# A change to a kernel

A Trainium2 kernel in Tile. Each change is traced through the code before it is run; then its result is given, and at the end why.

## The inputs

From the reference program:

~~~python
D_MODEL = 1024
BATCH = 1
SEQ = 2048
DEPTH = 1
ATTN_HEADS = 8
HEAD_DIM = 64
ATTN_WIDTH = ATTN_HEADS * HEAD_DIM
GMLP_GROUPS = 4
GMLP_GROUP_DIM = 128
GMLP_WIDTH = GMLP_GROUPS * GMLP_GROUP_DIM
MIX_WIDTH = ATTN_WIDTH + GMLP_WIDTH
IN_WIDTH = 3 * ATTN_WIDTH + 2 * GMLP_WIDTH
CHUNK = 128
WINDOW_DILATIONS = ((128, 1), (512, 4), (2048, 16))
BLOCK = 128
D_FF = 4 * D_MODEL
EPS = 1e-6
kernel_name = "hybrid_dilated_attn_gmlp_block"
_first_inputs = setup_inputs
_narrow_inputs = setup_inputs
_drawn_inputs = setup_inputs
def setup_inputs(seed: int = 0) -> dict:
    key = jax.random.key(seed)
    ks = jax.random.split(key, 16)
    f32 = jnp.float32
    def nrm(k, shape, scale):
        return jax.random.normal(k, shape, f32) * scale
    L = DEPTH
    return {
        "x": jax.random.normal(ks[0], (BATCH, SEQ, D_MODEL), f32),
        "norm1_g": 1.0 + nrm(ks[1], (L, D_MODEL), 0.02),
        "w_in": nrm(ks[2], (L, D_MODEL, IN_WIDTH), D_MODEL ** -0.5),
        "q_norm_g": 1.0 + nrm(ks[3], (L, HEAD_DIM), 0.02),
        "k_norm_g": 1.0 + nrm(ks[4], (L, HEAD_DIM), 0.02),
        "ln_v_g": 1.0 + nrm(ks[5], (L, GMLP_GROUPS, GMLP_GROUP_DIM), 0.02),
        "ln_v_b": nrm(ks[6], (L, GMLP_GROUPS, GMLP_GROUP_DIM), 0.02),
        "w_spatial": nrm(ks[7], (L, GMLP_GROUPS, CHUNK, CHUNK), CHUNK ** -0.5),
        "b_spatial": 1.0 + nrm(ks[8], (L, GMLP_GROUPS, CHUNK), 0.1),
        "attn_out_g": 1.0 + nrm(ks[9], (L, ATTN_WIDTH), 0.02),
        "gmlp_out_g": 1.0 + nrm(ks[10], (L, GMLP_WIDTH), 0.02),
        "w_out": nrm(ks[11], (L, MIX_WIDTH, D_MODEL), MIX_WIDTH ** -0.5),
        "norm2_g": 1.0 + nrm(ks[12], (L, D_MODEL), 0.02),
        "w_ff1": nrm(ks[13], (L, D_MODEL, D_FF), D_MODEL ** -0.5),
        "w_ff2": nrm(ks[14], (L, D_FF, D_MODEL), D_FF ** -0.5),
    }
def setup_inputs(seed=0):
    import zlib
    import numpy as np
    out = dict(_first_inputs(seed))
    spreads = {}
    factors = {'q_norm_g': 4.551,
     'k_norm_g': 5.818,
     'ln_v_g': 8.0,
     'ln_v_b': 8.0,
     'attn_out_g': 5.419,
     'gmlp_out_g': 5.092,
     'norm2_g': 3.817}
    for name, (base, spread) in spreads.items():
        noise = np.random.default_rng([zlib.crc32(name.encode()), seed]).standard_normal(out[name].shape)
        drawn = base * np.exp(spread * noise) if base else spread * noise
        out[name] = __import__('jax').numpy.asarray(drawn.astype(out[name].dtype))
    for name, factor in factors.items():
        out[name] = (out[name] * factor).astype(out[name].dtype)
    return out
def setup_inputs(seed=0):
    out = dict(_narrow_inputs(seed))
    wider = {'ln_v_g': 4.29, 'ln_v_b': 4.1, 'b_spatial': 3.53, 'attn_out_g': 3.97, 'gmlp_out_g': 3.99}
    for name, times in wider.items():
        mean = out[name].mean()
        out[name] = (mean + times * (out[name] - mean)).astype(out[name].dtype)
    return out
def setup_inputs(seed=0):
    import zlib
    import numpy as np
    out = dict(_drawn_inputs(seed))
    spreads = {}
    factors = {}
    for name, (base, spread) in spreads.items():
        noise = np.random.default_rng([zlib.crc32(name.encode()), seed]).standard_normal(out[name].shape)
        drawn = base * np.exp(spread * noise) if base else spread * noise
        out[name] = __import__('jax').numpy.asarray(drawn.astype(out[name].dtype))
    for name, factor in factors.items():
        out[name] = (out[name] * factor).astype(out[name].dtype)
    return out
~~~

## The kernel

This version passes the check below. Parts that the changes do not touch are left out, as marked.

~~~python
from contextlib import ExitStack
import concourse.bass as bass
import concourse.tile as tile
from concourse import mybir
from concourse.masks import make_identity
from concourse._compat import with_exitstack
F32 = mybir.dt.float32
F32R = mybir.dt.float32r
AF = mybir.ActivationFunctionType
ALU = mybir.AluOpType
AX = mybir.AxisListType
PSUM = bass.MemoryType.PSUM
DRAM = bass.MemoryType.DRAM
P = 128
S = 2048
D = 1024
H = 8
HD = 64
AW = H * HD
GW = 512
NG = 4
DFF = 4096
EPS = 1e-6
NT = S // P
# ... lines 25 to 35 stand in the diff
GEAT = 13
TML = 3
X0S = (-4, 9, 15, 20)
A0T, RTG = 1, ("m", "a", "rb")
WUL = (-2, -1, 2, 3, 7, 8, 13, 14)
# ... lines 41 to 64 left out
class Halves:
    def __init__(self, *tiles):
        self.tiles = [t.rearrange("p (k t) -> p k t", k=4) for t in tiles]
    def __getitem__(self, at):
        rows, k, cols = at
        if isinstance(k, slice):
            return self.tiles[k.start // 4][rows, :, cols]
        return self.tiles[k // 4][rows, k % 4, cols]
# ... lines 73 to 99 left out
):
# ... lines 101 to 103 left out
    w_in = w_in[0]
    w_out = w_out[0]
    w_ff1 = w_ff1[0]
    w_ff2 = w_ff2[0]
    out = out[0]
# ... lines 109 to 116 stand in the diff
    de_d = dram.tile([H, S], F32, name="de_d")
    ge_d = dram.tile([2, P, GW], F32, name="ge_d")
    at_d = dram.tile([AW, S], F32, name="at_d")
    x1_d = [dram.tile([512, D], F32, name=f"x1_d{b}") for b in range(S // 512)]
    A_OF = {1: ("11", "22", ALU.add), 2: ("21", "22", ALU.add), 3: ("11", None, None), 4: ("22", None, None),
# ... lines 122 to 124 left out
    C_OF = {1: (("11", ALU.add), ("22", ALU.add)), 2: (("21", ALU.add), ("22", ALU.subtract)),
            3: (("12", ALU.add), ("22", ALU.add)), 4: (("11", ALU.add), ("21", ALU.add)),
            5: (("11", ALU.subtract), ("12", ALU.add)), 6: (("22", ALU.add),), 7: (("11", ALU.add),)}
    h_d = [dram.tile([8, P, 4, 512], F32, name=f"h_d{b}") for b in range(2)]
# ... lines 129 to 138 left out
    def few(pool, n, tag, bufs=1, dtype=F32, fill=64):
        return pool.tile([P, fill // bufs], dtype, tag=tag, name=tag, bufs=bufs)[:, :n]
    def split_sb(dst_hi, dst_lo, raw, scale=None, on_pool=False):
        if on_pool and scale is not None:
            en.gpsimd.tensor_scalar(raw, raw, scale, None, ALU.mult)
            scale = None
        if scale is None:
            en.scalar.activation(dst_hi, raw, AF.Copy)
            (en.gpsimd if on_pool else en.vector).tensor_tensor(dst_lo, raw, f32(dst_hi), ALU.subtract)
        else:
            en.scalar.activation(dst_hi, raw, AF.Copy, scale=scale)
            en.vector.scalar_tensor_tensor(dst_lo, raw, scale, f32(dst_hi), ALU.mult, ALU.subtract)
    def split_ps(dst_hi, dst_lo, ps):
        en.scalar.activation(dst_hi, ps, AF.Copy)
        en.vector.tensor_tensor(dst_lo, ps, f32(dst_hi), ALU.subtract)
    def inv_rms(dst, ssq, n):
        en.vector.tensor_scalar(dst, ssq, 1.0 / n, EPS, ALU.mult, ALU.add)
        en.gpsimd.tensor_tensor(dst, dst, expo[: dst.shape[0], : dst.shape[1]], ALU.pow)
    def inv_rms_n(pool, dst, ssq, n, name):
        w = dst.shape[1]
# ... lines 159 to 161 left out
        en.scalar.activation(dst, v, AF.Sqrt)
        en.vector.reciprocal(dst, dst)
        en.vector.tensor_tensor(a, dst, dst, ALU.mult)
        en.vector.scalar_tensor_tensor(a, v, -0.5, a, ALU.mult, ALU.mult)
        en.vector.scalar_tensor_tensor(dst, a, 1.5, dst, ALU.add, ALU.mult)
    def gemm3(ps, pairs, by_pass=False):
        n = len(pairs)
        if by_pass:
            every = [(ah, bh) for ah, _, bh, _ in pairs]
            every += [p for ah, al, bh, bl in pairs for p in ((al, bh), (ah, bl))]
            for i, (a, b) in enumerate(every):
                en.tensor.matmul(ps, a, b, start=(i == 0), stop=(i == 3 * n - 1))
            return
        for i, (ah, al, bh, bl) in enumerate(pairs):
            en.tensor.matmul(ps, ah, bh, start=(i == 0), stop=False)
            en.tensor.matmul(ps, ah, bl, start=False, stop=False)
            en.tensor.matmul(ps, al, bh, start=False, stop=(i == n - 1))
    def load_x(t):
        xt = xrg_pool.tile([P, D], F32, tag="xt", name="xt", bufs=XRB)
        en.sync.dma_start(xt, x[t * P : (t + 1) * P, :])
        return xt
    def load_x_t(pool, pst, t, nxt=2, newton=False, tag="tr", xt=None, apart=False, into=None):
        if xt is None:
            xt = load_x(t)
        if into is None:
            xh = pool.tile([P, KD, P], F32R, tag="xh", name="xh", bufs=nxt)
            xl = pool.tile([P, KD, P], F32R, tag="xl", name="xl", bufs=nxt)
        else:
            xh, xl = into
# ... lines 191 to 200 left out
        transpose_split(pst, xt, xh, xl, tag)
# ... lines 202 to 205 left out
    def transpose_split(pst, src, dh, dl, tag="tr"):
# ... lines 207 to 212 left out
    def turn_h(pst, h, hT):
        hT3 = hT.rearrange("p (k t) -> p k t", k=KD)
        for k0 in (0, 4):
            ks = slice(k0, k0 + 4)
# ... lines 217 to 225 left out
        at = lambda name: half[int(name[0]) - 1, int(name[1]) - 1]
# ... lines 227 to 240 left out
    xrg = tc.tile_pool(name="xrg", bufs=1, side="right", reuse_waits="tile")
# ... lines 242 to 252 left out
    m16f = mk1[:, 0, 0:P].unsqueeze(1).broadcast_to([P, 4, P])
    def masks(m):
# ... lines 255 to 260 left out
        return mk[:, 0:256].unsqueeze(1).broadcast_to([P, 2, 256]), mk
# ... lines 262 to 264 left out
    def sweep1():
        if True:
            st, late = ExitStack(), ExitStack()
            wp = st.enter_context(tc.tile_pool(name="w1p", bufs=1, reuse_waits="tile"))
            xp = st.enter_context(tc.tile_pool(name="x1p", bufs=2, reuse_waits="tile"))
            pst = late.enter_context(tc.tile_pool(name="ps_t1", bufs=2, space=PSUM, side="right", reuse_waits="tile"))
            psm = st.enter_context(tc.tile_pool(name="ps_m1", bufs=4, space=PSUM, reuse_waits="tile"))
            pss = late.enter_context(tc.tile_pool(name="ps_s1", bufs=2, space=PSUM, side="right", reuse_waits="tile"))
            zh, zl = wg_tiles()
            wh = [zh] + [[wp.tile([P, AW], F32R, name=f"wh{c}_{k}") for k in range(KD)] for c in (1, 2)]
            wl = [zl] + [[wp.tile([P, AW], F32R, name=f"wl{c}_{k}") for k in range(KD)] for c in (1, 2)]
            vts = []
            for i in range(2):
                vt = wp.tile([P, H, VW], F32R, name=f"vt{i}")
                nc.gpsimd.memset(f32(vt[:, :, HD : HD + 2]), 1.0)
                vts.append(vt)
            gains = wp.tile([P, 32], F32, name="gains")
            gq, gqk = gains[:, 0:2], gains[:, 2:3]
            for half in range(2):
                rows = slice(half * HD, (half + 1) * HD)
                nc.scalar.dma_start(gq[rows, 0:1], q_norm_g[0].rearrange("(d o) -> d o", o=1))
                nc.scalar.dma_start(gq[rows, 1:2], k_norm_g[0].rearrange("(d o) -> d o", o=1))
            xs = [None] * NT
            en.pinned = PIN1
            xs[0], norm = load_x_t(xp, pst, 0, newton=True, apart=True, xt=x_0)
            with tc.tile_pool(name="stg", bufs=6, reuse_waits="tile") as stg:
                for c in range(3):
                    for k0 in range(0, KD, 2):
                        raw = stg.tile([P, 2, AW], F32, tag="wraw", name="wraw")
                        nc.sync.dma_start(
                            raw, w_in[k0 * P : (k0 + 2) * P, c * AW : (c + 1) * AW].rearrange("(k p) n -> p k n", p=P)
                        )
                        for k in (k0, k0 + 1):
                            split_sb(wh[c][k], wl[c][k], raw[:, k - k0, :], g1[:, k : k + 1], 8 * c + k in WP1)
                    if c == 0:
                        norm()
                        x_1 = load_x(1)
                        en.vector.scalar_tensor_tensor(gqk, gq[:, 0:1], HD ** -0.5, gq[:, 1:2], ALU.mult, ALU.mult)
# ... lines 303 to 305 left out
            sp = late.enter_context(tc.tile_pool(name="s1", bufs=2, side="right", reuse_waits="tile"))
            mrows = {}
            kring = sp.tile([P, NG, 1024], F32R, name="kring", bufs=1)
            def normed(ps, r):
                sq = sp.tile([P, AW], F32, tag="sq", name="sq", bufs=1)
                nc.scalar.activation(sq, ps, AF.Square, scale=r)
                ss = sp.tile([P, 2, H], F32, tag="qss", name="qss", bufs=4)
                nc.vector.tensor_reduce(ss[:, 0, :], sq.rearrange("p (h d) -> p h d", d=HD), axis=AX.X, op=ALU.add)
                inv_rms_n(sp, ss[:, 1, :], ss[:, 0, :], HD, "qnw")
                nc.vector.tensor_scalar(ss[:, 1, :], ss[:, 1, :], r, None, ALU.mult)
                qn = sp.tile([P, AW], F32, tag="qn", name="qn", bufs=2)
                nc.vector.tensor_tensor(
                    qn.rearrange("p (h d) -> p h d", d=HD),
                    ps.rearrange("p (h d) -> p h d", d=HD),
                    ss[:, 1, :].unsqueeze(2).broadcast_to([P, H, HD]),
                    ALU.mult,
                )
                return qn
            def transposed(qn, gain, hi, lo):
                pt = pst.tile([P, 4, P], F32, tag="tr", name="ps_tr")
                for j in range(4):
                    nc.tensor.transpose(pt[:, j, :], qn[:, j * P : (j + 1) * P], ident)
                if gain is None:
                    split_ps(hi, lo, pt)
                else:
# ... lines 331 to 353 stand in the diff
                    ps = pss.tile([P, 2, 256], F32, tag="sc", name="ps_sc")
                    for j, (qv, kv, mk, col) in enumerate(units[i : i + 2]):
                        order[0].matmul(ps[:, j, : mk.shape[1]], qv, kv, start=True, stop=True)
                    for j, (qv, kv, mk, col) in enumerate(units[i : i + 2]):
                        n = mk.shape[1]
                        jk = sp.tile([P, 256], F32, tag="jk", name="jk", bufs=1)
# ... lines 360 to 362 left out
            def max1(t, qhi):
                tg, pos = t % 4, t % 8
                m1 = few(sp, H, "m1", 2)
                units = []
                for h in (0, 2, 1, 3, 4, 6, 5, 7):
                    pr, hh = divmod(h, 2)
                    rows = slice(hh * HD, (hh + 1) * HD)
                    if t == 0:
                        kv, mk = kring[rows, pr, 0:P], mk_own
                    elif pos == 0:
                        kv, mk = kring[rows, pr, :].rearrange("p (b i) -> p b i", i=P)[:, 0::7, :], mk_op
                    else:
                        kv, mk = kring[rows, pr, (pos - 1) * P : (pos + 1) * P], mk_po
                    units.append((qhi[rows, pr, tg * P : (tg + 1) * P], kv, mk, h))
                maxima(m1, units)
                return m1
            def fold1(t, m1):
                pt = pst.tile([P, 4, P], F32, tag="tr", name="ps_tr")
                order[0].transpose(pt[:H, 0, :], m1, ident)
                if t % 4 == 0:
                    mrows[t // 4] = sp.tile([H, 512], F32, tag="mrow", name="mrow")
                order[1].tensor_copy(mrows[t // 4][:, t % 4 * P : (t % 4 + 1) * P], pt[:H, 0, :])
            def max4(G, m4, qhi, heads):
                half = G % 2
                units = []
                for h in heads:
                    pr, hh = divmod(h, 2)
                    rows = slice(hh * HD, (hh + 1) * HD)
                    for r in range(4):
                        if G == 0:
                            kv, mk = kring[rows, pr, r:512:4], mk_own
                        else:
                            kv, mk = kring[rows, pr, r::4], (mk_po if half == 1 else mk_op)
                        units.append((qhi[rows, pr, r::4], kv, mk, r * H + h))
                maxima(m4, units)
            def fold4(G, m4):
                pt = pst.tile([P, 4, P], F32, tag="tr", name="ps_tr")
                for r in range(4):
                    order[0].transpose(pt[:H, r, :], m4[:, r * H : (r + 1) * H], ident)
                mv = mrows[G].rearrange("p (i r) -> p r i", r=4)
                order[1].tensor_tensor(mv, pt[:H], mv, ALU.max)
# ... lines 404 to 410 stand in the diff
                G, tg = divmod(t, 4)
# ... lines 412 to 432 stand in the diff
                    fold1(t, los["m1"])
                    if tg == 3:
                        m4s[G] = sp.tile([P, 4 * H], F32, tag="m4", name="m4")
            def late4(t, n):
                G = t // 4 - 1
                if G < 0 or G not in m4s:
                    return
                tg = t % 4
                max4(G, m4s[G], qhis[G], range(tg * 2, tg * 2 + 2))
# ... lines 442 to 447 stand in the diff
                en.pinned = PINT if t < 1 else ()
                if 0 < t < NT - 1:
                    xs[t + 1] = load_x_t(xp, pst, t + 1, newton=True)
# ... lines 451 to 456 stand in the diff
                        xs[1] = load_x_t(xp, pst, 1, newton=True, xt=x_1)
# ... lines 458 to 472 stand in the diff
                late4(t, 2)
            behind(NT - 1, *last, 0)
# ... lines 475 to 482 stand in the diff
            behind(NT - 1, *last, 2)
            G = NT // 4 - 1
            nc.vector.memset(m4s[G], -3e38)
            def rest(heads):
                max4(G, m4s[G], qhis[G], heads)
                fold4(G, m4s[G])
                store_m(G, heads)
            rest(range(0, 2))
            st.close()
            def finish(pe, dve):
# ... lines 493 to 496 left out
                rest(range(RH, H))
                late.close()
            return finish
    def attention(finish, xnp, xs, tpe, wu):
        with ExitStack() as st:
            tp = st.enter_context(tc.tile_pool(name="a0", bufs=2, reuse_waits="tile"))
            cp = tp
            psm = st.enter_context(tc.tile_pool(name="ps_am", bufs=MXB, space=PSUM, reuse_waits="tile"))
            pe, act, dve, pool, sy = (InOrder(tc, e) for e in (nc.tensor, nc.scalar, nc.vector, nc.gpsimd, nc.sync))
# ... lines 506 to 531 stand in the diff
                        sy.dma_start(f32(V[1]), v_d[h].rearrange("(b i) c -> i b c", i=P))
                    else:
                        V[4] = v_tile(sp, "v4").rearrange("p (b r) c -> p b r c", r=4)
                        sy.dma_start(f32(V[4]), v_d[h].rearrange("(b i r) c -> i b r c", i=P, r=4))
                        V[16] = v_tile(sp, "v16")
                        sy.dma_start(f32(V[16]), v_d[h].rearrange("(i r) c -> i r c", r=16))
                m16 = few(tp, 16, "m16", 2)
                def group(r0, psm=psm, queue=sy):
# ... lines 540 to 546 stand in the diff
                        queue.dma_start(f32(q2[HD : HD + 1, :]), f32(nm))
                    def turn():
                        pe.transpose(ps[:16, 0, :], m16, ident)
                        later.append([0, row])
                    def reduce():
                        for j in range(4):
                            jk = tp.tile([P, P], F32, tag="jka", name="jka")
                            dve.tensor_tensor_reduce(
                                jk, ps[:, j, :], mk_own, 1.0, -3e38, ALU.add, ALU.max, accum_out=m16[:, r0 + j : r0 + j + 1]
                            )
                        if r0 == 12:
# ... lines 558 to 571 stand in the diff
            if X0S is None:
                xs[0] = next(more)(xnp)
            else:
                next(more)
            next(more)
            with tc.tile_pool(name="ps_ax", bufs=3, space=PSUM, reuse_waits="tile") as psx:
                for reduce in [group(r0, psx if r0 else psm, nc.scalar) for r0 in range(0, 16, 4)]:
                    reduce()
                due(True)
                due(True)
            next(more, None)
            sp = st.enter_context(tc.tile_pool(name="a1", bufs=2, reuse_waits="tile"))
            pss = st.enter_context(tc.tile_pool(name="ps_as", bufs=PSB, space=PSUM, reuse_waits="tile"))
            pso = st.enter_context(tc.tile_pool(name="ps_ao", bufs=8 - PSB - MXB, space=PSUM, reuse_waits="tile"))
# ... lines 586 to 594 stand in the diff
                dve.tensor_tensor(pm, pm, msk[:, :n] if len(msk.shape) == 2 else msk, ALU.add)
                ph = sp.tile([P, 512], F32R, tag="ph", name="ph", bufs=PB)
                pl = sp.tile([P, 512], F32R, tag="pl", name="pl", bufs=PB)
                act.activation(ph[:, :n], ps[:, :n], AF.Exp)
                act.activation(e[:, :n], ps[:, :n], AF.Exp)
                def split():
                    if i in LODS:
                        later.append([LOL, lambda: dve.tensor_tensor(pl[:, :n], e[:, :n], f32(ph[:, :n]), ALU.subtract)])
                    else:
                        pool.tensor_tensor(pl[:, :n], e[:, :n], f32(ph[:, :n]), ALU.subtract)
                splits.append(split)
# ... lines 606 to 608 left out
            def pv(o, v, ph, pl, first):
                pe.matmul(o[: HD + 1], v[:, 0 : HD + 1], ph, start=first, stop=False, skip_group_check=True)
                pe.matmul(o[: HD + 1], v[:, 0 : HD + 1], pl, start=False, stop=False, skip_group_check=True)
                pe.matmul(o[:HD], v[:, HD + 2 : VW], ph, start=False, stop=True, skip_group_check=True)
            def evacuate(g, dst, src):
                if g in EVA:
                    act.activation(dst, src, AF.Copy)
                else:
                    dve.tensor_copy(dst, src)
# ... lines 618 to 624 stand in the diff
                by_s = lambda t, s=16: t.rearrange("p (s i) -> p s i", s=s)
                qv, q2v = by_s(qh), by_s(q2)
                def pv1(b0, ph, pl):
                    col = 0
                    for b in (b0, b0 + 1):
# ... lines 630 to 633 left out
                        parts = [(g, 8 * w, slice(0, n if w < 3 else 8))]
                        if w == 3 and b < 15:
                            parts.append((g + 1, 0, slice(8, 16)))
                        for gg, i, cols in parts:
# ... lines 638 to 640 left out
                            o = by_s(banks[gg])[:, :, i : i + cols.stop - cols.start]
                            pv(o, V[1][:, b, :], hi[:, :, cols], lo[:, :, cols], first)
                        if w == 3:
                            later.append([EVL, lambda g=g: evacuate(
                                g, nacc[:, g * 512 : (g + 1) * 512].rearrange("p (i s) -> p s i", s=16), by_s(banks[g])
                            )])
                for b0 in range(0, 16, 2):
                    units = []
# ... lines 649 to 655 stand in the diff
                def pv4(r, c0, ph, pl):
                    if c0 == 0:
                        banks["r"] = new_bank()
                    o = by_s(banks["r"], 4)
                    col = 0
                    for cb in (c0, c0 + 1):
                        n = 64 if cb < 3 else 32
                        cs = slice(col, col + 4 * n)
                        pv(
                            o[:, :, 32 * cb : 32 * cb + n], V[4][:, cb, r, :],
                            by_s(ph[:, cs], 4), by_s(pl[:, cs], 4), cb == 0,
                        )
                        col += 4 * n
                def pv16(r, ph, pl):
                    o = banks["r"]
                    for c in range(4):
                        cs = slice(c * P, (c + 1) * P)
                        pv(o[:, cs], V[16][:, 4 * c + r, :], ph[:, cs], pl[:, cs], False)
                    def finish():
                        dve.tensor_tensor(nv[:, r], by_s(o, 4), nv[:, r], ALU.add)
                        if r == 3:
# ... lines 677 to 696 stand in the diff
                if step == X0S[0]:
                    ss = few(xnp, 2, "xss", 4)
                    xh = xnp.tile([P, KD, P], F32R, tag="xh", name="xh", bufs=1)
                    xl = xnp.tile([P, KD, P], F32R, tag="xl", name="xl", bufs=1)
                    xt = xrg_pool.tile([P, D], F32, tag="xt", name="xt", bufs=XRB)
                    sy.dma_start(xt, x[0:P, :])
                    xs[0] = xt, xh, xl, ss[:, 1:2]
                    raws["ss"] = ss
                if xs[0] is None:
                    return
                xt, xh, xl, rs = xs[0]
                for n, k0 in enumerate((0, 4)):
                    ks = slice(k0, k0 + 4)
                    if step == X0S[1 + n]:
                        ps = raws["x"] = psm.tile([P, 4, P], F32, tag="mx", name="ps_tr")
                        for k in range(4):
                            pe.transpose(ps[:, k, :], xt[:, (k0 + k) * P : (k0 + k + 1) * P], ident)
                    if step == X0S[1 + n] + 1:
                        act.activation(xh[:, ks, :], raws["x"], AF.Copy)
                    if step == X0S[1 + n] + 2:
                        dve.tensor_tensor(xl[:, ks, :], raws["x"], f32(xh[:, ks, :]), ALU.subtract)
                if step == X0S[3]:
                    xn = xnp.tile([P, D], F32, tag="xn", name="xn", bufs=1)
                    act.activation(xn, xt, AF.Square, accum_out=raws["ss"][:, 0:1])
                if step == X0S[3] + 1:
                    dve.tensor_scalar(rs, raws["ss"][:, 0:1], 1.0 / D, EPS, ALU.mult, ALU.add)
                    pool.tensor_tensor(rs, rs, expo[:, 0:1], ALU.pow)
# ... lines 724 to 730 stand in the diff
                    first_x(step)
                for k in range(KD):
                    gain = g1[:, k : k + 1]
                    if step == WUL[k]:
                        raws[k] = xnp.tile([P, 512], F32, tag="wraw", name="wraw", bufs=WRB)
                        sy.dma_start(raws[k], w_in[k * P : (k + 1) * P, 3 * AW : 3 * AW + GW])
                    if step == WUH[k]:
                        act.activation(wu[k], raws[k], AF.Copy, scale=gain)
                    if step == WUH[k] + 1:
# ... lines 740 to 749 stand in the diff
                    if len(pend) > PD:
                        f, a = pend.pop(0)
# ... lines 752 to 757 stand in the diff
                    if h + 1 < H and i0 in MXAT:
                        later.append([0, group(4 * MXAT.index(i0))])
                    weights(len(jobs) * (h - H + 1) + i)
            for split in splits:
                split()
            step = len(jobs)
            for f, a in pend:
                f(*a)
                due()
                weights(step)
                step += 1
            due(True)
    def sweep2(xnp, xs, pst, wu):
        if True:
            st, late = ExitStack(), ExitStack()
            wuh, wul = [wu[:KD], wg["h"]], [wu[KD:], wg["l"]]
            w2p = tc.tile_pool(name="w2p", bufs=1, side="right", reuse_waits="tile")
            wp = w2p.__enter__()
            gp = st.enter_context(tc.tile_pool(name="s2g", bufs=1, reuse_waits="tile"))
            sp = late.enter_context(tc.tile_pool(name="s2", bufs=2, side="right", reuse_waits="tile"))
            psm = late.enter_context(tc.tile_pool(name="ps_m2", bufs=5, space=PSUM, reuse_waits="tile"))
            psr = late.enter_context(tc.tile_pool(name="ps_r2", bufs=1, space=PSUM, reuse_waits="tile"))
            woh, wol = (
                [
                    blocks([wp.tile([P, 2, 512], F32R, tag=f"wo{a}{c}{k}", name=f"wo{a}{c}{k}") for k in range(KD // 2)])
# ... lines 783 to 786 left out
            def load_w(hi, lo, src, gains, share=9):
                for k in range(KD):
                    tag, n = (("m", 2), ("a", 1), ("m", 2), ("rb", 1))[k % 4]
                    raw = sp.tile([P, 512], F32, tag=tag, name="wraw", bufs=n)
                    en.sync.dma_start(raw, src[k * P : (k + 1) * P, :])
                    split_sb(hi[k], lo[k], raw, gains[:, k : k + 1], k % share == share - 1)
            lng = gp.tile([P, GW], F32, name="lng")
            lnb = gp.tile([P, GW], F32, name="lnb")
            wsh = gp.tile([P, NG, P], F32R, name="wsh")
            wsl = gp.tile([P, NG, P], F32R, name="wsl")
            go_b = few(wp, KD + NG, "go")
            go, bsp = go_b[:, :KD], go_b[:, KD:]
            def constants():
                en.scalar.dma_start(lng, ln_v_g.rearrange("o g c -> o (g c)").broadcast_to([P, GW]))
                en.scalar.dma_start(lnb, ln_v_b.rearrange("o g c -> o (g c)").broadcast_to([P, GW]))
# ... lines 802 to 804 left out
                wsr = xnp.tile([P, GW], F32, tag="wraw", name="wsr", bufs=WRB)
                en.scalar.dma_start(wsr.rearrange("t (g s) -> t g s", g=NG), w_spatial[0].rearrange("g t s -> t g s"))
                en.gpsimd.affine_select(
                    wsr.rearrange("t (g s) -> t g s", g=NG), wsr.rearrange("t (g s) -> t g s", g=NG),
                    [[0, NG], [-1, P]], ALU.is_ge, 0.0, base=0, channel_multiplier=1,
                )
                return lambda: transpose_split(pst, wsr, wsh, wsl)
            def gemm_g(t):
                _, xh, xl, r = xs[t]
                if t >= NT - 2:
                    return None
                pg = psm.tile([P, GW], F32, tag="mm", name="ps_mm")
                gemm3(pg, [(xh[:, k, :], xl[:, k, :], wuh[1][k], wul[1][k]) for k in range(KD)])
                return pg
            def mixer(t, pg):
                _, xh, xl, r = xs[t]
                if t < NT - 2:
                    g = gp.tile([P, GW], F32, tag="gg", name="gg")
                else:
                    g = ges[t - NT + 2]
# ... lines 825 to 828 left out
                st6 = few(gp, NG * 6, "st6", 2).rearrange("p (g s) -> p g s", g=NG)
                mv = few(gp, NG * 2, "mv", 2).rearrange("p (g s) -> p g s", g=NG)
                rs = few(gp, NG, "rs", 2)
                vec = InOrder(tc, nc.vector) if LNP <= t else en.vector
                for j in range(NG):
                    vec.bn_stats(st6[:, j, :], g[:, j * P : (j + 1) * P])
                for j in range(NG):
                    vec.bn_aggr(mv[:, j, :], st6[:, j, :])
                inv_rms(rs, mv[:, :, 1], 1)
                for j in range(NG):
# ... lines 839 to 842 left out
                gh = gp.tile([P, GW], F32R, tag="gh", name="gh")
                gl = gp.tile([P, GW], F32R, tag="gl", name="gl")
                split_sb(gh, gl, g, on_pool=PG)
                pu = psm.tile([P, GW], F32, tag="mm", name="ps_mm")
# ... lines 847 to 852 left out
                pz = psm.tile([P, NG, P], F32, tag="mm", name="ps_mm")
# ... lines 854 to 892 left out
            def norm_a(s1):
                pr = psr.tile([P, 1], F32, tag="r", name="ps_r")
# ... lines 895 to 901 left out
                pm = psm.tile([P, 512], F32, tag="mm", name="ps_mm")
# ... lines 903 to 906 left out
                pa = psm.tile([P, 512], F32, tag="mm", name="ps_mm")
# ... lines 908 to 925 left out
                    sums_h(t // 2, hts.pop(t - 1), hts.pop(t), lambda: xnp.tile([P, 512], F32, tag="wraw", name="hsum", bufs=WRB), en.vector)
# ... lines 927 to 933 left out
            for t in range(NT):
# ... lines 935 to 964 left out
                if 0 < t < NT - 1:
                    pg = gemm_g(t + 1)
                    if GEAT <= t < GEAT + 2:
                        ges.append(gp.tile([P, GW], F32, tag="gg", name="ge"))
# ... lines 969 to 978 left out
    def mlp(pst, late, rest, xnp, tpe, wop, close):
# ... lines 980 to 986 left out
        with ExitStack() as st, ExitStack() as f1:
# ... lines 988 to 994 left out
            raws = in_turn(*(lambda t=t: xnp.tile([P, 1024], F32, tag=t, name="raw", bufs=1) for t in ("xh", "xl", "xn")))
            new_op = in_turn(
                *(lambda n=n: wp.tile([P, 2, 4, P], F32R, tag=f"a{n}", name="wop") for n in range(1)),
                *(lambda: xrg_pool.tile([P, 2, 4, P], F32R, tag="xt", name="wop", bufs=XRB) for _ in range(XRB)),
                *(lambda n=n: wop.tile([P, 2, 4, P], F32R, tag=f"wol1{n}", name="wop") for n in range(4)),
            )
            pairs = lambda pool, tags: blocks([pool.tile([P, 2, 512], F32R, tag=t, name="hop") for t in tags])
# ... lines 1002 to 1033 left out
            def t_raws(i, half, tiles):
                for c in range(half * NH, (half + 1) * NH, 2):
                    parts = []
                    for at in B_OF[i][:2]:
                        if at is not None:
                            fh, dh = nb(at)
                            r = next(tiles)
                            src = w_ff2[2 * c * P : (2 * c + 4) * P, dh * 512 : (dh + 1) * 512]
# ... lines 1042 to 1062 left out
                    r = xnp.tile([P, 4, P], F32, tag="wraw", name="as", bufs=WRB)
# ... lines 1064 to 1086 left out
            def ff1(j, tb, wops):
# ... lines 1088 to 1134 left out
                for i in (1, 2, 6, 7):
                    first, second, op = A_OF[i]
                    dst = c_tile() if i < 3 else f[first]
# ... lines 1138 to 1140 left out
                lambda n=n: wgp_pool.tile([P, 2, 512], F32, tag=f"zh{n}", name="raw") for n in range(4)
# ... lines 1142 to 1161 left out
            def both(pool, tag, shape, **kw):
                t = pool.tile([P, 2] + shape[1:], F32R, tag=tag, name="split", **kw)
                return [t[:, 0], t[:, 1]]
# ... lines 1165 to 1193 left out
            last = {at: max(ORDER2.index(i) for i in C_OF if any(c == at for c, _ in C_OF[i])) for at in ("11", "12", "21", "22")}
            def ff2(i, half, n, ts, s):
# ... lines 1196 to 1202 left out
                for at, op in C_OF[i]:
                    th, dh = nb(at)
                    gt = 2 * n + th
                    if gt not in accs:
                        accs[gt] = wop.tile([P, D], F32, tag=next(places), name=f"acc{gt}")
# ... lines 1208 to 1228 left out
    xnp_ = tc.tile_pool(name="xnp", bufs=1, reuse_waits="tile")
    xnp = xnp_.__enter__()
    xs, wu = [None] * NT, []
    tpe_ = tc.tile_pool(name="a0e", bufs=1, reuse_waits="tile")
    tpe = tpe_.__enter__()
# ... lines 1234 to 1248 left out
def kernel(**inputs):
# ... lines 1250 to 1256 left out
    for name in _INS:
        a = _np.ascontiguousarray(inputs[name])
        arrays[f"in_{name}_dram"] = a
        args.append(nc.dram_tensor(f"in_{name}_dram", a.shape, _mybir.dt.from_np(a.dtype), kind="ExternalInput").ap())
    for i, (shape, dtype) in enumerate(_OUTS):
        dt = _mybir.dt.from_np(_np.dtype(dtype))
        args.append(nc.dram_tensor(f"out_{i}_dram", shape, dt, kind="ExternalOutput").ap())
# ... lines 1264 to 1268 left out
~~~

## The check

Each version is built for the chip and then run in the instruction-level simulator with its race detector on. The run must end, and the outputs must be finite and agree with the reference within bounds. A version can fail by a data race, a semaphore race, a deadlock, NaN or inf, wrong values, a read of memory that it has not written, or a refusal by the build. The simulator fills memory that was never written with NaN and refuses most reads of bytes that still belong to an earlier tile. Tile gives a tile its slot at its first write; tiles of one tag take their slots in the order in which the code first writes them, while other ready work may be reordered; a deadlock over slots is found when the kernel is built.

## Change 1, to the kernel above

~~~diff
--- before.py
+++ after.py
@@ -25,11 +25,11 @@
 KD = D // P
 VW = 2 * HD + 2
 NEG = -30000.0
-PD, PB, EB, LOL, EVL = 4, 5, 4, 2, 1
+PD, PB, EB, LOL, EVL = 4, 5, 3, 1, 1
 LODS = (9, 19)
 EVA = (0, 1, 2, 3)
-MXAT = (5, 8, 11, 14)
-V1AT, V4AT = 12, 4
+MXAT = (6, 9, 11, 13)
+V1AT, V4AT, K1AT = 12, 4, 9
 XRB = 3
 X0AT = 0
 WRB, WPS = 2, 9
@@ -109,8 +109,7 @@
     f32 = lambda t: t.bitcast(F32)
     const = ctx.enter_context(tc.tile_pool(name="const", bufs=1))
     dram = ctx.enter_context(tc.tile_pool(name="dram", bufs=1, space=DRAM))
-    qt_d = dram.tile([H, P, S], F32, name="qt_d")
-    kt_d = dram.tile([H, P, S], F32, name="kt_d")
+    qt_d, kt_d, k4_d, k16_d = (dram.tile([NG, 2, P, S], F32, name=f"{n}_d") for n in ("qt", "kt", "k4", "k16"))
     v_d = dram.tile([H, S, VW], F32, name="v_d")
     mx_d = dram.tile([H, S], F32, name="mx_d")
     rd_d = dram.tile([H, S], F32, name="rd_d")
@@ -331,23 +330,27 @@
                     nc.scalar.activation(hi, pt, AF.Copy, scale=gain)
                     nc.vector.scalar_tensor_tensor(lo, pt, gain, f32(hi), ALU.mult, ALU.subtract)
             def store_t(dst, part, src, toks):
-                for hh in range(2):
-                    nc.sync.dma_start(
-                        dst[hh::2, part * HD : (part + 1) * HD, toks].rearrange("h d t -> d h t"),
-                        f32(src[hh * HD : (hh + 1) * HD]),
-                    )
-            def store_q(G):
-                for pr in range(NG):
-                    for part, src in ((0, f32(qhis[G])), (1, qlos[G])):
-                        qp = sp.tile([P, 16, 32], F32, tag="qp", name="qp", bufs=2)
-                        nc.gpsimd.tensor_copy(qp, src[:, pr, :].rearrange("p (i s) -> p s i", s=16))
-                        for hh in range(2):
-                            nc.sync.dma_start(
-                                qt_d[2 * pr + hh, part * HD : (part + 1) * HD, :].rearrange("d (s i) -> d s i", s=16)[
-                                    :, :, G * 32 : (G + 1) * 32
-                                ],
-                                qp[hh * HD : (hh + 1) * HD],
-                            )
+                nc.sync.dma_start(dst[:, part, :, toks].rearrange("g p t -> p g t"), f32(src))
+            def store_by(dst, m, G, pr, part, src):
+                end = G == NT // 4 - 1
+                n = 512 // m
+                tag = "qn" if part == 0 and end else "qp"
+                qp = sp.tile([P, AW], F32, tag=tag, name="qp", bufs=2).rearrange("p (s i) -> p s i", s=m)
+                src = f32(src).rearrange("p (i s) -> p s i", s=m)
+                if part == 0:
+                    nc.scalar.activation(qp, src, AF.Copy)
+                else:
+                    nc.gpsimd.tensor_copy(qp, src)
+                queue = nc.scalar if part == 1 and end else nc.sync
+                queue.dma_start(dst[pr, part].rearrange("p (s i) -> p s i", s=m)[:, :, G * n : (G + 1) * n], qp)
+            def store_g(G, prs):
+                cols = slice((G % 2) * 512, (G % 2 + 1) * 512)
+                for pr in prs:
+                    for part, k, q in ((0, kring[:, pr, cols], qhis[G][:, pr, :]), (1, klos[G][:, pr, :], qlos[G][:, pr, :])):
+                        store_by(qt_d, 16, G, pr, part, q)
+                        store_by(k16_d, 16, G, pr, part, k)
+                    store_by(k4_d, 4, G, pr, 0, kring[:, pr, cols])
+                    store_by(k4_d, 4, G, pr, 1, klos[G][:, pr, :])
             order = [nc.tensor, nc.vector]
             def maxima(m, units):
                 for i in range(0, len(units), 2):
@@ -404,7 +407,7 @@
             def store_m(G, heads):
                 rows = slice(heads[0], heads[-1] + 1)
                 nc.scalar.dma_start(mx_d[rows, G * 512 : (G + 1) * 512], mrows[G][rows, :])
-            qhis, qlos = {}, {}
+            qhis, qlos, klos = {}, {}, {}
             los = {}
             m4s = {}
             def behind(t, qn, kn, step):
@@ -412,21 +415,22 @@
                 if step == 0:
                     if tg == 0:
                         qhis[G] = sp.tile([P, NG, 512], F32R, tag="qhi", name="qhi")
-                        qlos[G] = sp.tile([P, NG, 512], F32, tag="qlo", name="qlo", bufs=1)
-                    los["k"] = sp.tile([P, NG, P], F32R, tag="klo", name="klo")
+                        qlos[G] = sp.tile([P, NG, 512], F32R, tag="qlo", name="qlo", bufs=1)
+                        klos[G] = sp.tile([P, NG, 512], F32R, tag="klo", name="klo", bufs=1)
                     pos = t % 8
                     toks = slice(t * P, (t + 1) * P)
                     cols = slice(tg * P, (tg + 1) * P)
                     transposed(qn, gqk, qhis[G][:, :, cols], qlos[G][:, :, cols])
-                    transposed(kn, None, kring[:, :, pos * P : (pos + 1) * P], los["k"])
-                    store_t(kt_d, 1, los["k"], toks)
+                    transposed(kn, None, kring[:, :, pos * P : (pos + 1) * P], klos[G][:, :, cols])
                     if G == NT // 4 - 1:
                         store_t(kt_d, 0, kring[:, :, pos * P : (pos + 1) * P], toks)
+                        store_t(kt_d, 1, klos[G][:, :, cols], toks)
                     elif tg == 3:
                         gt = slice(G * 512, (G + 1) * 512)
                         store_t(kt_d, 0, kring[:, :, (G % 2) * 512 : (G % 2 + 1) * 512], gt)
+                        store_t(kt_d, 1, klos[G], gt)
                     if tg == 3:
-                        store_q(G)
+                        store_g(G, range(NG))
                 elif step == 1:
                     los["m1"] = max1(t, qhis[G])
                 else:
@@ -442,6 +446,10 @@
                 if tg == 3:
                     fold4(G, m4s.pop(G))
                     store_m(G, range(H))
+            def keep_v(t, ps, r):
+                vt = vts[t % 2]
+                split_sb(vt[:, :, 0:HD], vt[:, :, HD + 2 : VW], ps.rearrange("p (h d) -> p h d", d=HD), r)
+                nc.sync.dma_start(v_d[:, t * P : (t + 1) * P, :].rearrange("h t c -> t h c"), f32(vt))
             last = None
             gsrc = w_in[:, 3 * AW + GW : 3 * AW + 2 * GW]
             for t in range(NT):
@@ -451,6 +459,9 @@
                 _, xh, xl, r = xs[t]
                 ns = []
                 for c in range(3):
+                    if c == 2 and t >= NT - 2:
+                        behind(t - 1, *last, c)
+                        continue
                     ps = psm.tile([P, AW], F32, tag="mm", name="ps_mm")
                     gemm3(ps, [(xh[:, k, :], xl[:, k, :], wh[c][k], wl[c][k]) for k in range(KD)], (t, c) in BYP)
                     if (t, c) == (0, X1AT):
@@ -458,15 +469,13 @@
                     if c < 2:
                         ns.append(normed(ps, r))
                     else:
-                        vt = vts[t % 2]
-                        split_sb(vt[:, :, 0:HD], vt[:, :, HD + 2 : VW], ps.rearrange("p (h d) -> p h d", d=HD), r)
-                        nc.sync.dma_start(v_d[:, t * P : (t + 1) * P, :].rearrange("h t c -> t h c"), f32(vt))
+                        keep_v(t, ps, r)
                     if last is not None:
                         behind(t - 1, *last, c)
                     if t == NT - 1 and c == 0:
                         wg["h"], wg["l"] = wg_tiles()
                         for k in range(KD):
-                            raw = sp.tile([P, AW], F32, tag="graw", name="graw", bufs=2)
+                            raw = sp.tile([P, AW], F32, tag="qp", name="graw", bufs=2)
                             nc.sync.dma_start(raw, gsrc[k * P : (k + 1) * P, :])
                             split_sb(wg["h"][k], wg["l"][k], raw, g1[:, k : k + 1])
                 last = ns
@@ -475,8 +484,13 @@
             for t in (NT - 2, NT - 1):
                 _, xh, xl, r = xs[t]
                 ps = psm.tile([P, AW], F32, tag="mm", name="ps_mm")
+                gemm3(ps, [(xh[:, k, :], xl[:, k, :], wh[2][k], wl[2][k]) for k in range(KD)])
+                keep_v(t, ps, r)
+            for t in (NT - 2, NT - 1):
+                _, xh, xl, r = xs[t]
+                ps = psm.tile([P, AW], F32, tag="mm", name="ps_mm")
                 gemm3(ps, [(xh[:, k, :], xl[:, k, :], wg["h"][k], wg["l"][k]) for k in range(KD)])
-                ge = sp.tile([P, GW], F32, tag="graw", name="ge")
+                ge = sp.tile([P, GW], F32, tag="qp", name="ge", bufs=2)
                 nc.scalar.activation(ge, ps, AF.Copy, scale=r)
                 nc.scalar.dma_start(ge_d[t - NT + 2], ge)
             behind(NT - 1, *last, 1)
@@ -506,26 +520,28 @@
             def v_tile(pool, tag):
                 t = pool.tile([P, 16 * VW + 32], F32R, tag=tag, name=tag, bufs=1)
                 return t[:, : 16 * VW].rearrange("p (b c) -> p b c", c=VW)
-            k2s = []
+            k2 = tpe.tile([P, S], F32R, tag="k2", name="k2", bufs=1)[: HD + 1]
+            nc.gpsimd.memset(f32(k2[HD : HD + 1, :]), 1.0)
             def prepare(h):
+                pr, rows = h // 2, slice(h % 2 * HD, (h % 2 + 1) * HD)
                 kq = tp if h % 2 else tpe
-                ks = kq.tile([P, S], F32R, tag="ks", name="ks", bufs=1)
+                k16 = kq.tile([P, S], F32R, tag="ks", name="k16", bufs=1)
                 qh = kq.tile([P, S], F32R, tag="qh", name="qh", bufs=1)
                 q2 = kq.tile([P, S], F32R, tag="q2", name="q2", bufs=1)[: HD + 1]
-                if h < 2:
-                    k2s.append(kq.tile([P, S], F32R, tag="k2", name="k2", bufs=1)[: HD + 1])
-                    nc.gpsimd.memset(f32(k2s[h][HD : HD + 1, :]), 1.0)
-                k2 = k2s[h % 2]
-                sy.dma_start(f32(qh[0:HD, :]), qt_d[h, 0:HD, :])
-                sy.dma_start(f32(ks[0:HD, :]), kt_d[h, 0:HD, :])
-                sy.dma_start(f32(ks[HD:P, :]), kt_d[h, HD:P, :])
-                sy.dma_start(f32(q2[0:HD, :]), qt_d[h, HD:P, :])
-                sy.dma_start(f32(qh[HD:P, :]), qt_d[h, 0:HD, :])
-                sy.dma_start(f32(k2[0:HD, :]), kt_d[h, 0:HD, :])
+                both = lambda t: t[pr, :, rows, :]
+                sy.dma_start(f32(k16), both(k16_d))
+                sy.dma_start(f32(qh), qt_d[pr, 0:1, rows, :].broadcast_to([2, HD, S]))
+                sy.dma_start(f32(q2[0:HD, :]), qt_d[pr, 1, rows, :])
                 m14 = few(tp, 16, "m14", 2)
                 nc.scalar.dma_start(m14, mx_d[h].rearrange("(i r) -> i r", r=16))
                 V = {}
-                T = [ks, qh, k2, q2, V]
+                T = [qh, q2, k16, V]
+                def load_k(m):
+                    k = (tp if m == 1 else sp).tile([P, S], F32R, tag=f"k{m}", name=f"k{m}", bufs=1)
+                    T.append(k)
+                    sy.dma_start(f32(k), both(kt_d if m == 1 else k4_d))
+                    if m == 1:
+                        sy.dma_start(f32(k2[0:HD, :]), kt_d[pr, 0, rows, :])
                 def load_v(part):
                     if part == 1:
                         V[1] = v_tile(tp, "v1")
@@ -540,7 +556,7 @@
                     ps = psm.tile([P, 4, P], F32, tag="mx", name="ps_mx")
                     for j in range(4):
                         s = r0 + j
-                        pe.matmul(ps[:, j, :], qh[0:HD, s * P : (s + 1) * P], ks[0:HD, s::16], start=True, stop=True)
+                        pe.matmul(ps[:, j, :], qh[0:HD, s * P : (s + 1) * P], k16[0:HD, s * P : (s + 1) * P], start=True, stop=True)
                     def row():
                         nm = tp.tile([P, P], F32R, tag="nm", name="nm", bufs=1)[:16]
                         dve.tensor_scalar(nm, ps[:16, 0, :], -1.0, None, ALU.mult)
@@ -558,14 +574,15 @@
                             dve.tensor_tensor(m16, m16, m14, ALU.max)
                             later.append([0, turn])
                     return reduce
-                return T, group, load_v
+                return T, group, load_v, load_k
             later, splits = [], []
             def due(everything=False):
                 now = [x for x in later if everything or x[0] <= 0]
                 later[:] = [[n - 1, f] for n, f in later if not (everything or n <= 0)]
                 for _, f in now:
                     f()
-            T, group, load_v = prepare(0)
+            T, group, load_v, load_k = prepare(0)
+            load_k(1)
             load_v(1)
             act.activation(root, ones_c, AF.Exp)
             more = finish(pe, dve)
@@ -586,9 +603,9 @@
             def scores(units, msk, i):
                 ps = pss.tile([P, 512], F32, tag="sc", name="ps_as")
                 n = 0
-                for ks, k2, qh, q2, w in units:
-                    pe.matmul(ps[:, n : n + w], ks, qh, start=True, stop=False)
-                    pe.matmul(ps[:, n : n + w], k2, q2, start=False, stop=True)
+                for pairs, w in units:
+                    for j, (k, q) in enumerate(pairs):
+                        pe.matmul(ps[:, n : n + w], k, q, start=j == 0, stop=j == len(pairs) - 1)
                     n += w
                 e = sp.tile([P, 512], F32, tag="e", name="e", bufs=EB)
                 pm = ps[:, :n] if len(msk.shape) == 2 else ps.rearrange("p (a i) -> p a i", a=msk.shape[1])
@@ -618,7 +635,8 @@
             def new_bank():
                 return pso.tile([HD + 1, 512], F32, tag="o", name="ps_o")
             def head_jobs(h, T):
-                ks, qh, k2, q2, V = T
+                qh, q2, k16, V, ks, k4 = T
+                ones = k2[HD : HD + 1, 0:P]
                 nacc = sp.tile([HD + 1, S], F32, tag="nacc", name="nacc")
                 jobs = []
                 banks = {}
@@ -649,7 +667,7 @@
                     for b in (b0, b0 + 1):
                         n = 16 if b < 15 else 8
                         kk, qq = slice(b * P, (b + 1) * P), slice(8 * b, 8 * b + n)
-                        units.append((ks[:, kk], k2[:, kk], qv[:, :, qq], q2v[:, :, qq], 16 * n))
+                        units.append((((ks[:, kk], qv[:, :, qq]), (k2[:, kk], q2v[:, :, qq])), 16 * n))
                     jobs.append((units, m16t if b0 < 14 else m16e, lambda ph, pl, b0=b0: pv1(b0, ph, pl)))
                 qv, q2v = (t.rearrange("p (c r i) -> p r c i", c=4, r=4) for t in (qh, q2))
                 nv = nacc.rearrange("p (i c r) -> p r c i", c=4, r=4)
@@ -677,20 +695,21 @@
                             sy.dma_start(de_d[h : h + 1, :], nacc[HD : HD + 1, :])
                             sy.dma_start(at_d[h * HD : (h + 1) * HD, :], nacc[:HD, :])
                     later.append([EVL, finish])
+                def three(k, q, q2):
+                    return (ones, q2[HD : HD + 1]), (k, q), (k[0:HD], q2[0:HD])
                 for r in range(4):
                     for c0 in (0, 2):
                         units = []
                         for cb in (c0, c0 + 1):
                             n = 64 if cb < 3 else 32
-                            s0 = r + cb * 512
-                            kk, qq = slice(s0, s0 + 509, 4), slice(32 * cb, 32 * cb + n)
-                            units.append((ks[:, kk], k2[:, kk], qv[:, r, :, qq], q2v[:, r, :, qq], 4 * n))
+                            kk, qq = slice(512 * r + cb * P, 512 * r + (cb + 1) * P), slice(32 * cb, 32 * cb + n)
+                            units.append((three(k4[:, kk], qv[:, r, :, qq], q2v[:, r, :, qq]), 4 * n))
                         jobs.append((units, m4t if c0 == 0 else m4e, lambda ph, pl, r=r, c0=c0: pv4(r, c0, ph, pl)))
                     units = []
                     for c in range(4):
                         s = 4 * c + r
-                        kk, qq = slice(s, None, 16), slice(s * P, (s + 1) * P)
-                        units.append((ks[:, kk], k2[:, kk], qh[:, qq], q2[:, qq], P))
+                        kk = slice(s * P, (s + 1) * P)
+                        units.append((three(k16[:, kk], qh[:, kk], q2[:, kk]), P))
                     jobs.append((units, m16f, lambda ph, pl, r=r: pv16(r, ph, pl)))
                 return jobs
             def first_x(step):
@@ -724,7 +743,7 @@
             raws = {}
             def weights(step):
                 if step == 0:
-                    for tag in ("ks", "qh", "q2", "k2"):
+                    for tag in ("qh", "ks", "q2", "k2"):
                         w = tpe.tile([P, 4, GW], F32R, tag=tag, name="wu", bufs=1)
                         wu.extend(w[:, k, :] for k in range(4))
                 if X0S is not None:
@@ -740,10 +759,11 @@
                         dve.scalar_tensor_tensor(wu[KD + k], raws[k], gain, f32(wu[k]), ALU.mult, ALU.subtract)
             pend = []
             for h in range(H):
+                load_k(4)
                 jobs = head_jobs(h, T)
                 load_now = load_v
                 if h + 1 < H:
-                    T, group, load_v = prepare(h + 1)
+                    T, group, load_v, load_k = prepare(h + 1)
                 for i, (units, msk, fin) in enumerate(jobs):
                     pend.append((fin, scores(units, msk, i)))
                     due()
@@ -752,6 +772,8 @@
                         f(*a)
                     if i == V4AT:
                         load_now(4)
+                    if h + 1 < H and i == K1AT:
+                        load_k(1)
                     if h + 1 < H and i == V1AT:
                         load_v(1)
                     i0 = i - HS0 if h == 0 else i
~~~

### Trace

1. Hunks in order.
   - Constants: `EB` 4 to 3, `LOL` 2 to 1, `MXAT` moved, `K1AT = 9` new.
   - DRAM: `qt_d`, `kt_d`, `k4_d`, `k16_d`, each `[NG, 2, P, S]`, replace two `[H, P, S]` tiles.
   - `store_t` becomes one DMA; `store_by` and `store_g` replace `store_q`, on tags "qp" and "qn".
   - `klos` is `[P, NG, 512]`, bufs=1; `qlos` becomes F32R.
   - `keep_v` is factored out, and for tiles 14 and 15 moves past the loop.
   - "graw" and `ge` move to tag "qp".
   - `prepare`: one `k2` in `tpe` for all heads; `load_k(1)` fills "k1" and `k2`; `load_k(4)` fills "k4".
   - `scores` takes lists of pairs; `three` gives matmuls of K=1, 128 and 64, and `ones` is a slice of `k2`.
   - `weights`: tag order becomes `("qh", "ks", "q2", "k2")`.

2. Are the DRAM layouts consistent? `store_by` with m=16 puts token 16·i+s in column 128·s+i, with i running G*32 to G*32+31. `group` reads `k16[0:HD, s * P : (s + 1) * P]`, the tokens of the old `ks[0:HD, s::16]`. With m=4 the column is 512·r+i for token 4·i+r; `slice(512 * r + cb * P, ...)` gives tokens cb·512+r+4j, equal to the old `slice(s0, s0 + 509, 4)`. Partitions run hh·64+d, and `rows` selects h % 2. These agree.

3. DMA shapes: `both(k16_d)` is `[2, 64, S]` into `[128, S]`. Row-major order gives partition part·64+d, so hi lies in 0-63 and lo in 64-127. Unequal shapes with equal counts already occur in `queue.dma_start(f32(q2[HD : HD + 1, :]), f32(nm))`, `[1, 2048]` from `[16, 128]`. The broadcast repeats only the source.

4. Sums: old pairs gave k_hi·q_hi + k_lo·q_hi, then k_hi·q_lo plus 1·(−max). `three` gives `ones` with row HD of `q2`, the full K=128 product, then `k[0:HD]` with `q2[0:HD]`. The terms match, `start` falls on the first pair and `stop` on the third. Both operands of the K=1 product start at partition 64.

5. Sweep 1 slots. `klos` costs 4·512·4 = 8192 bytes once, where "klo" cost 2048 twice; "graw" at 2048 twice goes away. The sum is unchanged. At t=15, `store_g(3, ...)` takes "qn" slots while `last` holds two; `transposed(qn, ...)` and `transposed(kn, ...)` are issued before it, and steps 1 and 2 do not read them. `klos[G+1]` is first written after every store of `klos[G]` has been issued. No cycle there.

6. The `gemm3` in front of `keep_v` for tiles 14 and 15 reads `wh[2]`, which lives in `wp` until `st.close()`, later than those calls. The overwritten gate slot was `wh[0]`, last read at (15, 0) before `wg_tiles()`. That closes by order.

7. Names and order in `T`: `prepare` builds `[qh, q2, k16, V]`, `load_k(1)` appends `ks`, `load_k(4)` appends `k4`, and `head_jobs` unpacks in that order. For head 0, `load_k(1)` is called straight after `prepare(0)`; for later heads, at i=9 of the previous head. `load_k(4)` comes at each head's start, when `sp` exists. Each head has 8 + 12 = 20 jobs; jobs 0-7 read `ks` and all of `k2`, so the reload at i=9 comes after their issue. "k4" is reloaded after job 19 of the previous head has been issued. These hold.

8. Row tiles: within one bank, `k[0:HD]` on rows 0-63 is followed by the next unit's `ones` at row 64. The Trainium skill's PSUM page says two TensorE writes from different row tiles of one tiling mode into one bank and quadrant collide. Here the products have K=64 and K=1, so the modes may differ; the Trainium skill does not say what happens then. This stays an open, secondary risk.

9. Who else uses the slot of `k2`? Before, even heads used `tpe` and odd heads used `tp`, so during head 7 the `tpe` tag "k2" was idle. Now `k2 = tpe.tile(..., tag="k2", bufs=1)` serves head 7 too. In `weights`, step = 20·(h−7)+i, so step 0 is head 7, job 0. There the four tags yield `wu[0:4]` on "qh", `wu[4:8]` on "ks", `wu[8:12]` on "q2", `wu[12:16]` on "k2". Head 7 keeps its own `k16`, `qh` and `q2` in `tp`, so the first three tags are free. The fourth is not.

10. When is the new "k2" tile first written? `wu[KD + k]` for k=4 is `wu[12]`, written by `dve.scalar_tensor_tensor` at `step == WUH[k] + 1`. `WUH` is in left-out lines. The printed `WUL` loads raw k=4 at step 7, k=5 at 8, k=6 at 13 and k=7 at 14 into "wraw" with `WRB` = 2. The pace of two slots points to the k=4 raw being consumed near or before step 13; step 7 is the earliest possible.

11. When is the old `k2` last read? `ones = k2[HD : HD + 1, 0:P]` is in every `three` unit, which covers jobs 8 to 19. The old tile is therefore freed only after the job 19 scores, issued at step 19 of head 7.

12. Follow a write at about step 11. `dve` is an `InOrder` queue. The write of `wu[12]` waits for the release of `k2`, hence for the PE matmuls of job 19. Those need a "sc" slot, and `pss` has `PSB` of them, fewer than the eight PSUM banks less `MXB`. The slot frees after the two Exp activations of an earlier job, which follow `dve.tensor_tensor(pm, pm, ...)` of that job. For job 13 or so, that mask add stands behind the blocked write in the DVE order. PE waits for ACT, ACT for DVE, and DVE for PE: a cycle.

13. Could another instruction free it? The `ones` reads cannot move ahead, since `pe` is in order too and their banks need the masks. Only a `WUH[4]` near the very end (about step 18 or more, the drain being steps 20-23) would avoid the cycle. The previous version had no reason for that, and the diff does not alter `WUH`. The new tag order moves only "qh" and "ks"; "k2" stays last, which suits the whole `k2` reads of jobs 0-7 but not `ones`.

14. Remaining places. `MXAT` ends at 13 instead of 14, so the final row of `q2` comes earlier. Attention SBUF gains 8192 bytes for "k4" and loses 2048 from `EB`; the total cannot be formed from the printed lines. `EB` 3 and `LOL` 1 shift only slot timing.

15. Weighing: the `k2` slot cycle would be met while building, ahead of any simulated collision. It depends on the unseen `WUH[4]`, but the printed loads make an early value far likelier. The forecast is a deadlock over the "k2" slot; row tiles and SBUF space are lesser risks.

Verdict before the run: it deadlocks (chance of passing: 20 in 100).

### Result

The version deadlocked.

~~~text
DeadlockException: Deadlock detected!
Tile xt_9030 (needed by I-9031, InstDMACopy from kernel.py::180) is waiting for a slot of tag 'xt' (without tag= or offset=, a tile's tag is its name) of pool 'xrg' (bufs=3); all of that tag's slots are held by xt_7820, xt_8535, xt_8805.
Tile wraw_8249 (needed by I-8250, InstDMACopy from kernel.py::63) is waiting for a slot of tag 'wraw' (without tag= or offset=, a tile's tag is its name) of pool 'xnp' (bufs=2); all of that tag's slots are held by wraw_8094, wraw_8116.
Tile wu_7930 (needed by I-8219, InstTensorScalarPtr from kernel.py::63) is waiting for a slot of tag 'k2' of pool 'a0e' (bufs=1); all of that tag's slots are held by k2_3985.
Tile ps_as_8333 (needed by I-8334, InstMatmult from kernel.py::63) is waiting for a slot of tag 'sc' of pool 'ps_as' (bufs=4); all of that tag's slots are held by ps_as_8221, ps_as_8251, ps_as_8279, ps_as_8305.
If the tiles on a line above must be live at the same time, raise bufs= for their tag or give some of them another tag.
  line 1286, in kernel: with _tile.TileContext(nc) as tc:
~~~

## Trying a fix

Steps 9 to 12 found this fault. `k2_3985` holds the only "k2" slot of `a0e` through the `ones` reads; `wu_7930`, needed by I-8219, waits for it. All four "sc" slots are held, so `ps_as_8333` cannot start. Move `ones` to the unused row 64 of the "nm" tile.

~~~diff
--- before.py
+++ after.py
@@ -523,4 +523,6 @@
             k2 = tpe.tile([P, S], F32R, tag="k2", name="k2", bufs=1)[: HD + 1]
             nc.gpsimd.memset(f32(k2[HD : HD + 1, :]), 1.0)
+            aux = tp.tile([P, P], F32R, tag="nm", name="nm", bufs=1)
+            nc.gpsimd.memset(f32(aux[HD : HD + 1, :]), 1.0)
             def prepare(h):
                 pr, rows = h // 2, slice(h % 2 * HD, (h % 2 + 1) * HD)
@@ -559,5 +561,5 @@
                         pe.matmul(ps[:, j, :], qh[0:HD, s * P : (s + 1) * P], k16[0:HD, s * P : (s + 1) * P], start=True, stop=True)
                     def row():
-                        nm = tp.tile([P, P], F32R, tag="nm", name="nm", bufs=1)[:16]
+                        nm = aux[:16]
                         dve.tensor_scalar(nm, ps[:16, 0, :], -1.0, None, ALU.mult)
                         queue.dma_start(f32(q2[HD : HD + 1, :]), f32(nm))
@@ -637,5 +639,5 @@
             def head_jobs(h, T):
                 qh, q2, k16, V, ks, k4 = T
-                ones = k2[HD : HD + 1, 0:P]
+                ones = aux[HD : HD + 1, :]
                 nacc = sp.tile([HD + 1, S], F32, tag="nacc", name="nacc")
                 jobs = []
~~~

The last read of `k2` becomes job 7 of head 7, issued before the raw of k=4 is used, so `wu[12]` waits only for work ahead of it. The "nm" tile already had 128 rows, so no space is added. Its rows 0-15 are rewritten per head behind the DMA that reads them, while row 64 stays constant. The risks are dependencies tracked over the whole tile and a later fault that the deadlock hid. Chance of passing: 77 in 100.

The patched version passed the check.

The patched version passed in the simulator, with the race detector on; it was not run on a chip. The patch cures the fault: `wu[12:16]` keep the "k2" tag and their request at step 0. It gives up no part of change 1. The run does not show how finely dependencies within the tile are tracked, so it leaves open whether a write of rows 0-15 now also waits for earlier reads of `ones`. The printed code shows no other place to mend.

## Why change 1 failed

A tile's slot is free only after its last reader, and a reader of one row through another name holds all of it. An in-order engine must not wait there for work that needs its own later instructions. Before change 1, odd heads had `k2` in `tp`, so the `tpe` slot was idle in head 7. The late reads were there already, for the old units of jobs 8 to 19 read `k2[:, kk]`. Change 1 reduced them to `ones`, but for head 7 it moved them to the `tpe` slot.

On a chip. The build stops while the instructions are being ordered, so no program exists and nothing reaches a chip.

The trace in hindsight. Steps 9 to 12 decided it: the "k2" slot, the late `ones` reads, and the in-order DVE write in front of mask adds.

Step 13 sets its bound, "about step 18 or more", too late as far as the "sc" slots go. With four of them, a write issued after job 15's mask add would leave one slot each for jobs 16 to 19.

Step 10 inferred an early `WUH[4]` from the printed `WUL`, since `WUH` is left out; the result bears it out. Step 13's remark on the tag order holds: with `ones` elsewhere, the request for "k2" can stay at step 0.

Step 8's row-tile doubt was not settled by the build that stopped. The patched version still has the `three` products and passed the simulator, which leaves open what a chip does with them.

To carry over. When tiles that alternated between two pools are merged into one, list every later tile of that pool and tag, and find the last reader of the merged tile, slices under another name included, before an in-order engine's first write to the next one.
